# A change to a kernel

A Trainium2 kernel in Tile. Each change is traced through the code before it is run; then its result is given, and at the end why.

## The inputs

From the reference program:

~~~python
D_MODEL = 1024
BATCH = 1
SEQ = 512
DEPTH = 2
N_A = DEPTH // 2
N_B = DEPTH - N_A
CONV_WIDTH = 31
N_HEADS = 8
HEAD_DIM = 64
V_DIM = 2 * HEAD_DIM
QK_WIDTH = 2 * N_HEADS * HEAD_DIM
V_WIDTH = N_HEADS * V_DIM
N_BUCKETS = 32
MAX_DISTANCE = 128
Q_BLOCK = 128
N_EXPERTS = 16
N_GROUPS = 4
EXPERTS_PER_GROUP = N_EXPERTS // N_GROUPS
TOP_K = 2
D_EXPERT = 512
ALPHA = (2.0 * DEPTH) ** 0.25
BETA = (8.0 * DEPTH) ** -0.25
LN_EPS = 1e-5
kernel_name = "yoco_conformer_diffattn_grouped_moe"
_drawn_inputs = setup_inputs
def setup_inputs(seed: int = 0) -> dict:
    key = jax.random.key(seed)
    ks = jax.random.split(key, 32)
    nrm = jax.random.normal
    D, f32 = D_MODEL, jnp.float32
    w_kv_k = nrm(ks[9], (D, QK_WIDTH), f32) * D ** -0.5
    w_kv_v = nrm(ks[10], (D, V_WIDTH), f32) * D ** -0.5 * BETA
    return {
        "x": nrm(ks[0], (BATCH, SEQ, D), f32),
        "a_w_pw1": nrm(ks[1], (N_A, D, 2 * D), f32) * D ** -0.5,
        "a_b_pw1": 0.02 * nrm(ks[2], (N_A, 2 * D), f32),
        "a_w_dw": nrm(ks[3], (N_A, CONV_WIDTH, D), f32) * CONV_WIDTH ** -0.5,
        "a_b_dw": 0.02 * nrm(ks[4], (N_A, D), f32),
        "a_ln_g": 1.0 + 0.02 * nrm(ks[5], (N_A, D), f32),
        "a_ln_b": 0.02 * nrm(ks[6], (N_A, D), f32),
        "a_w_pw2": nrm(ks[7], (N_A, D, D), f32) * D ** -0.5 * BETA,
        "a_b_pw2": 0.02 * nrm(ks[8], (N_A, D), f32),
        "w_kv": jnp.concatenate([w_kv_k, w_kv_v], axis=1),
        "b_w_q": nrm(ks[11], (N_B, D, QK_WIDTH), f32) * D ** -0.5,
        "b_lambda": 0.1 * nrm(ks[12], (N_B, 4, HEAD_DIM), f32),
        "b_subln_g": 1.0 + 0.02 * nrm(ks[13], (N_B, V_DIM), f32),
        "b_w_o": nrm(ks[14], (N_B, V_WIDTH, D), f32) * V_WIDTH ** -0.5 * BETA,
        "rel_bias": 0.5 * nrm(ks[15], (N_BUCKETS, N_HEADS), f32),
        "ln_mix_g": 1.0 + 0.02 * nrm(ks[16], (DEPTH, D), f32),
        "ln_mix_b": 0.02 * nrm(ks[17], (DEPTH, D), f32),
        "ln_ffn_g": 1.0 + 0.02 * nrm(ks[18], (DEPTH, D), f32),
        "ln_ffn_b": 0.02 * nrm(ks[19], (DEPTH, D), f32),
        "router_w": nrm(ks[20], (D, N_EXPERTS), f32) * D ** -0.5,
        "router_bias": 0.01 * nrm(ks[21], (N_EXPERTS,), f32),
        "moe_w_gate": nrm(ks[22], (DEPTH, N_EXPERTS, D, D_EXPERT), f32) * D ** -0.5,
        "moe_w_up": nrm(ks[23], (DEPTH, N_EXPERTS, D, D_EXPERT), f32) * D ** -0.5,
        "moe_w_down": nrm(ks[24], (DEPTH, N_EXPERTS, D_EXPERT, D), f32) * D_EXPERT ** -0.5 * BETA,
    }
def setup_inputs(seed=0):
    import zlib
    import numpy as np
    out = dict(_drawn_inputs(seed))
    spreads = {}
    factors = {'a_b_pw1': 3.638, 'b_subln_g': 4.482}
    for name, (base, spread) in spreads.items():
        noise = np.random.default_rng([zlib.crc32(name.encode()), seed]).standard_normal(out[name].shape)
        drawn = base * np.exp(spread * noise) if base else spread * noise
        out[name] = __import__('jax').numpy.asarray(drawn.astype(out[name].dtype))
    for name, factor in factors.items():
        out[name] = (out[name] * factor).astype(out[name].dtype)
    return out
~~~

## The kernel

This version passes the check below. Parts that the changes do not touch are left out, as marked.

~~~python
import math
from contextlib import ExitStack
import numpy as np
import concourse.bass as bass
import concourse.tile as tile
from concourse import mybir
from concourse._compat import with_exitstack
F32 = mybir.dt.float32
F32R = mybir.dt.float32r
F16 = mybir.dt.float16
I32 = mybir.dt.int32
AF = mybir.ActivationFunctionType
ALU = mybir.AluOpType
AX = mybir.AxisListType
PSUM = bass.MemoryType.PSUM
DRAM = bass.MemoryType.DRAM
P = 128
D = 1024
T = 512
NT = T // P
KC = D // P
TAPS = 31
HEADS = 8
E = 16
NG = 4
F = 512
EPS = 1e-5
ALPHA = 4.0 ** 0.25
LAM0 = 0.8 - 0.6 * math.exp(-0.3 * 1)
BIG = 1.0e30
MAX_EXTRA = 7
RAW = 4
PE_CHUNKS = (5, 6, 7)
C_ID, C_TRI, C_IOTA, C_TID, C_REV, C_EXP, C_T16 = 0, 128, 256, 384, 388, 404, 420
C_W = 676
L_REL = 384
def shape_constants():
    c = np.zeros((P, C_W), np.float32)
    p = np.arange(P)
# ... lines 40 to 53 left out
    for i in range(L_REL):
        if rel[i] >= 0:
            oh[bucket[i], i] += 1
            oh[31, i] -= 1
        else:
            oh[32, i] = -BIG
    return c, oh
@with_exitstack
def trunk(ctx: ExitStack, tc, x, a_w_pw1, a_b_pw1, a_w_dw, a_b_dw, a_ln_g, a_ln_b, a_w_pw2, a_b_pw2,
          w_kv, b_w_q, b_lambda, b_subln_g, b_w_o, rel_bias,
          ln_mix_g, ln_mix_b, ln_ffn_g, ln_ffn_b,
          router_w, router_bias, moe_w_gate, moe_w_up, moe_w_down, cst, relhot, out):
    nc = tc.nc
    V, A, G, S, PE = nc.vector, nc.scalar, nc.gpsimd, nc.sync, nc.tensor
    uid = [0]
    def nm(s):
        uid[0] += 1
        return f"{s}_{uid[0]}"
    cp = ctx.enter_context(tc.tile_pool(name="cp", bufs=1))
    ring = ctx.enter_context(tc.tile_pool(name="ring", bufs=4))
    pst = ExitStack()
    psum = {}
    def psum_plan(**tags):
        pst.close()
        p = pst.enter_context(tc.tile_pool(name=nm("ps"), bufs=1, space=PSUM, reuse_waits="tile"))
        psum.clear()
        for t, n in tags.items():
            psum[t] = (p, n)
    dr = ctx.enter_context(tc.tile_pool(name="dr", bufs=1, space=DRAM))
    def pbank(tag, shape):
        p, n = psum[tag]
        return p.tile(shape, F32, tag=tag, name=nm(tag), bufs=n)
    def bank(shape):
        return pbank("mm", shape)
    def tbank(shape):
        return pbank("tp", shape)
    psum_plan(mm=6, tp=2)
    def piece(src, shape):
        raw = ring.tile(shape, F32, tag="raw", name=nm("raw"), bufs=RAW)
        if isinstance(src, (list, tuple)):
            for i, part in enumerate(src):
                S.dma_start(raw[:, i], part)
        else:
            S.dma_start(raw, src)
        hi = ring.tile(shape, F32R, tag="hi", name=nm("hi"))
        lo = ring.tile(shape, F32R, tag="lo", name=nm("lo"))
        A.activation(hi, raw, AF.Copy)
        V.tensor_tensor(lo, raw, hi.bitcast(F32), op=ALU.subtract)
        return hi, lo
    def split(hi, lo, src):
        A.activation(hi, src, AF.Copy)
        V.tensor_tensor(lo, src, hi.bitcast(F32), op=ALU.subtract)
    def dense_pieces(w, c0):
        v = w[:, c0:c0 + 512].rearrange("(h j p) c -> h p j c", h=2, p=P)
        return [piece(v[h], [P, 4, 512]) for h in range(2)]
    def mm3(acc, sh, sl, mh, ml, first, last):
        PE.matmul(acc, sh, mh, start=first, stop=False)
        PE.matmul(acc, sh, ml, start=False, stop=False)
        PE.matmul(acc, sl, mh, start=False, stop=last)
    xs = [dr.tile([T, D], F32, name=f"xs{i}") for i in range(3)]
    ys = [dr.tile([T, D], F32, name=f"ys{i}") for i in range(2)]
    brel = dr.tile([HEADS, P, L_REL], F32, name="brel")
    ident = cp.tile([P, P], F32, name="ident")
    A.dma_start(ident, cst[:, C_ID:C_ID + P])
    cs = cp.tile([P, C_W - P], F32, name="cs")
# ... lines 119 to 122 left out
    mhalf = cp.tile([P, 8], F32, name="mhalf")
    V.memset(mhalf, -0.5)
    ones = cp.tile([P, P], F32, name="ones")
    V.memset(ones, 1.0)
    ones16 = cp.tile([P, P], F16, name="ones16")
    V.memset(ones16, 1.0)
    tri16 = cp.tile([P, P], F16, name="tri16")
    V.tensor_copy(tri16, cs[:, C_TRI - P:C_TRI - P + P])
    iota1 = cp.tile([P, P], F16, name="iota1")
    V.tensor_copy(iota1, cs[:, C_IOTA - P:C_IOTA - P + P])
    tidp = cp.tile([P, NT], F16, name="tidp")
    V.tensor_scalar(tidp, tid, 1.0, None, op0=ALU.add)
    rw = cp.tile([P, KC, E], F32, name="rw")
    rb = cp.tile([P, E], F32, name="rb")
    def rstd_of(dst, var, n, scale=None):
        t = cp.tile([P, 8], F32, tag="rs_t", name=nm("rs_t"), bufs=4)
        if scale is None:
            V.tensor_scalar(t[:, :n], var, EPS, None, op0=ALU.add)
        else:
            V.tensor_scalar(t[:, :n], var, scale, EPS, op0=ALU.mult, op1=ALU.add)
        G.tensor_tensor(dst, t[:, :n], mhalf[:, :n], op=ALU.pow)
    def layer_norm(r, g_bc, b_bc):
        st = cp.tile([P, 2, 6], F32, tag="ln_st", name=nm("ln_st"), bufs=4)
        for h in range(2):
            V.bn_stats(st[:, h], r[:, h * 512:(h + 1) * 512])
        mv = cp.tile([P, 2], F32, tag="ln_mv", name=nm("ln_mv"), bufs=4)
        V.bn_aggr(mv, st)
        rs = cp.tile([P, 1], F32, tag="ln_rs", name=nm("ln_rs"), bufs=4)
        rstd_of(rs, mv[:, 1:2], 1)
        for h in range(2):
            c = slice(h * 512, (h + 1) * 512)
            V.scalar_tensor_tensor(r[:, c], r[:, c], mv[:, 0:1], g_bc[:, c], op0=ALU.subtract, op1=ALU.mult)
        for h in range(2):
            c = slice(h * 512, (h + 1) * 512)
            V.scalar_tensor_tensor(r[:, c], r[:, c], rs[:, 0:1], b_bc[:, c], op0=ALU.mult, op1=ALU.add)
    def vec_bc(pool, src, name):
        t = pool.tile([P, D], F32, name=nm(name), tag=name)
        S.dma_start(t, src[None, :].to_broadcast([P, D]))
        return t
    def transpose_tokens(dsts, src, strided):
        v = src.rearrange("t (p j) -> t j p", j=KC) if strided else src.rearrange("t (j p) -> t j p", p=P)
        for h in range(2):
            pt = tbank([P, 4, P])
            for j in range(4):
                PE.transpose(pt[:, j], v[:, 4 * h + j], ident)
            dsts(h, pt)
    def router_logits(lg, tb, xt, pool, bufs=2):
        rxT = pool.tile([P, KC, P], F32, tag="rxT", name=nm("rxT"), bufs=bufs)
        transpose_tokens(lambda h, pt: A.activation(rxT[:, 4 * h:4 * h + 4], pt, AF.Copy), xt, False)
        pl = tbank([P, E])
        for j in range(KC):
            PE.matmul(pl, rxT[:, j], rw[:, j], start=(j == 0), stop=(j == KC - 1))
        V.tensor_copy(lg[:, tb], pl)
    def t4(name, shape, dt=F32):
        return cp.tile(shape, dt, tag=name, name=nm(name))
    def route(lg):
        rev_b = rev[:, None, :].to_broadcast([P, NT, E])
        aff = t4("aff", [P, NT, E])
        A.activation(aff, lg, AF.Sigmoid)
        sel = t4("sel", [P, NT, E])
        V.tensor_tensor(sel, aff, rb[:, None, :].to_broadcast([P, NT, E]), op=ALU.add)
        s5 = sel.rearrange("p t (g a b) -> p (t g) a b", g=NG, a=2)
        mx = t4("gmx", [P, NT * NG, 2])
        mn = t4("gmn", [P, NT * NG, 2])
        V.tensor_tensor(mx, s5[:, :, :, 0], s5[:, :, :, 1], op=ALU.max)
        V.tensor_tensor(mn, s5[:, :, :, 0], s5[:, :, :, 1], op=ALU.min)
        q1 = t4("gq1", [P, NT * NG])
        q2 = t4("gq2", [P, NT * NG])
        q3 = t4("gq3", [P, NT * NG])
        V.tensor_tensor(q2, mx[:, :, 0], mx[:, :, 1], op=ALU.min)
        V.tensor_tensor(q3, mn[:, :, 0], mn[:, :, 1], op=ALU.max)
        V.tensor_tensor(q1, mx[:, :, 0], mx[:, :, 1], op=ALU.max)
        V.tensor_tensor(q2, q2, q3, op=ALU.max)
        V.tensor_tensor(q1, q1, q2, op=ALU.add)
        q1v = q1.rearrange("p (t g) -> p t g", g=NG)
        m1 = t4("gm1", [P, NT, 1])
        def first_hot(dst, key, revb, n, op):
            V.tensor_reduce(m1, key, axis=AX.X, op=ALU.max)
            V.tensor_tensor(dst, key, m1.to_broadcast([P, NT, n]), op=ALU.is_equal)
            V.tensor_tensor(dst, dst, revb, op=ALU.mult)
            V.tensor_reduce(m1, dst, axis=AX.X, op=ALU.max)
            V.tensor_tensor(dst, dst, m1.to_broadcast([P, NT, n]), op=op)
        gn = t4("gn", [P, NT, NG])
        first_hot(gn, q1v, rev[:, None, 0:NG].to_broadcast([P, NT, NG]), NG, ALU.not_equal)
        s4 = sel.rearrange("p t (g e) -> p t g e", g=NG)
        V.scalar_tensor_tensor(s4, gn[:, :, :, None].to_broadcast([P, NT, NG, 4]), -BIG, s4, op0=ALU.mult, op1=ALU.add)
        o1 = t4("o1", [P, NT, E])
        o2 = t4("o2", [P, NT, E])
        first_hot(o1, sel, rev_b, E, ALU.is_equal)
        V.scalar_tensor_tensor(sel, o1, -4.0 * BIG, sel, op0=ALU.mult, op1=ALU.add)
        first_hot(o2, sel, rev_b, E, ALU.is_equal)
        msk = t4("msk", [P, NT, E], F16)
        V.tensor_tensor(msk, o1, o2, op=ALU.add)
        pc = bank([P, NT + 1, E])
        PE.matmul(pc[:, 0:NT], tri16, msk, start=True, stop=False)
        for b in range(NT - 1):
            PE.matmul(pc[:, b + 1:NT], ones16, msk[:, b:b + 1].to_broadcast([P, NT - 1 - b, E]),
                      start=False, stop=(b == NT - 2))
        pos = t4("pos", [P, NT, E])
        V.scalar_tensor_tensor(pos, pc[:, 0:NT], 1.0, msk, op0=ALU.add, op1=ALU.mult)
        for b in range(NT):
            PE.matmul(pc[:, NT], ones16, msk[:, b], start=(b == 0), stop=(b == NT - 1))
        return dict(pos=pos, msk=msk, aff=aff, pc=pc, m1=m1, gt=o1)
    def route_gates(R):
        g, m1 = R["gt"], R["m1"]
        V.tensor_tensor(g, R["aff"], R["msk"], op=ALU.mult)
        V.tensor_reduce(m1, g, axis=AX.X, op=ALU.add)
        V.reciprocal(m1, m1)
        V.tensor_tensor(g, g, m1.to_broadcast([P, NT, E]), op=ALU.mult)
        gp = t4("gp", [P, NT, E, 3], F16)
        V.tensor_copy(gp[:, :, :, 0], g)
        for k in (1, 2):
            V.tensor_tensor(g, g, gp[:, :, :, k - 1], op=ALU.subtract)
            V.tensor_scalar(g, g, 4096.0, None, op0=ALU.mult)
            V.tensor_copy(gp[:, :, :, k], g)
        R["gp"] = gp
        cnt = t4("cnt", [P, E])
        V.tensor_copy(cnt, R["pc"][:, NT])
        nb = t4("nb", [P, E])
        nb2 = t4("nb2", [P, E])
        V.tensor_scalar(nb, cnt, float(P), None, op0=ALU.is_gt)
        for k in (2, 3):
            V.tensor_scalar(nb2, cnt, float(k * P), None, op0=ALU.is_gt)
            V.tensor_tensor(nb, nb, nb2, op=ALU.add)
        nx = t4("nx", [P, 1])
        V.tensor_reduce(nx, nb, axis=AX.X, op=ALU.add)
        nxi = t4("nxi", [P, 1], I32)
        V.tensor_copy(nxi, nx)
        R["nb"], R["nxi"] = nb, nxi
    def moe(l, R, xsrc, ydst):
        with ExitStack() as st:
            mp = st.enter_context(tc.tile_pool(name=f"moe{l}", bufs=2, reuse_waits="tile"))
            xg_bufs = [mp.tile([P, D], F32, name=f"xg{i}_{l}", tag=f"xg{i}", bufs=1) for i in range(3)]
            for t in xg_bufs:
                G.memset(t, 0.0)
            def onehot(pcol):
                oh = mp.tile([P, NT, P], F16, tag="oh", name=nm("oh"), bufs=3)
                V.tensor_tensor(oh, iota1[:, None, :].to_broadcast([P, NT, P]),
                                pcol.to_broadcast([P, NT, P]), op=ALU.is_equal)
                return oh
            def slot_rows(ips, n):
                pad = mp.tile([P, 4], F32, tag="pad", name=nm("pad"))
                V.tensor_scalar(pad[:, :n], ips, 0.0, 4096.0, op0=ALU.is_equal, op1=ALU.mult)
                ix = mp.tile([P, 4], I32, tag="ix", name=nm("ix"), bufs=8)
                V.scalar_tensor_tensor(ix[:, :n], ips, -1.0, pad[:, :n], op0=ALU.add, op1=ALU.add)
                return ix
            def slot_gates(gps, n):
                sg = mp.tile([P, 4], F32, tag="sgate", name=nm("sgate"), bufs=8)
                t = mp.tile([P, 4], F32, tag="sgt", name=nm("sgt"))
                V.tensor_scalar(t[:, :n], gps[:, :, 2], 2.0 ** -24, None, op0=ALU.mult)
                V.scalar_tensor_tensor(t[:, :n], gps[:, :, 1], 2.0 ** -12, t[:, :n], op0=ALU.mult, op1=ALU.add)
                V.tensor_tensor(sg[:, :n], t[:, :n], gps[:, :, 0], op=ALU.add)
                return sg
            def gather(ixcol, i):
                xg = xg_bufs[i % 3]
                G.indirect_dma_start(out=xg, out_offset=None, in_=xsrc[:, :],
                                     in_offset=bass.IndirectOffsetOnAxis(ap=ixcol, axis=0),
                                     bounds_check=T - 1, oob_is_err=False)
                return xg
            def transposed(xg):
                xh = mp.tile([P, KC, P], F32R, tag="xgh", name=nm("xgh"))
                xl = mp.tile([P, KC, P], F32R, tag="xgl", name=nm("xgl"))
                transpose_tokens(lambda h, pt: split(xh[:, 4 * h:4 * h + 4], xl[:, 4 * h:4 * h + 4], pt), xg, True)
                return xh, xl
            def halves_in(w):
                v = w.rearrange("(p j) f -> p j f", j=KC)
                return [piece(v[:, 4 * h:4 * h + 4], [P, 4, F]) for h in range(2)]
            def halves_out(w):
                v = w.rearrange("(p j) d -> p j d", j=4)
                return [piece(v[:, 2 * h:2 * h + 2], [P, 2, D]) for h in range(2)]
            def project(xh, xl, w):
                acc = bank([P, F])
                for h in range(2):
                    wh, wl = w[h]
                    for j in range(4):
                        k = 4 * h + j
                        mm3(acc, xh[:, k], xl[:, k], wh[:, j], wl[:, j], k == 0, k == KC - 1)
                return acc
            def expert(wg, wu, wd, xT, ixcol, gcol):
                xh, xl = xT
                g = project(xh, xl, halves_in(wg))
                sg = mp.tile([P, F], F32, tag="sg", name=nm("sg"))
                A.activation(sg, g, AF.Silu)
                u = project(xh, xl, halves_in(wu))
                hh = mp.tile([P, F], F32, tag="hh", name=nm("hh"))
                V.tensor_tensor(hh, sg, u, op=ALU.mult)
                hT = mp.tile([P, 4, P], F32R, tag="hTh", name=nm("hTh"))
                hL = mp.tile([P, 4, P], F32R, tag="hTl", name=nm("hTl"))
                hv = hh.rearrange("t (p j) -> t j p", j=4)
                pt = tbank([P, 4, P])
                for j in range(4):
                    PE.transpose(pt[:, j], hv[:, j], ident)
                split(hT, hL, pt)
                wdp = halves_out(wd)
                y = mp.tile([P, D], F32, tag="y", name=nm("y"))
# ... lines 318 to 325 left out
                for n in range(2):
                    A.activation(y[:, n * 512:(n + 1) * 512], accs[n], AF.Copy, scale=gcol)
                G.indirect_dma_start(out=ydst[:, :], out_offset=bass.IndirectOffsetOnAxis(ap=ixcol, axis=0),
                                     in_=y, in_offset=None, bounds_check=T - 1, oob_is_err=False,
                                     compute_op=ALU.add)
            rows, gate = {}, {}
            def find_rows(es, ohs):
                ips = tbank([P, len(es)])
                for k, e in enumerate(es):
                    ohs[e] = onehot(R["pos"][:, :, e:e + 1])
                    for b in range(NT):
                        PE.matmul(ips[:, k:k + 1], ohs[e][:, b], tidp[:, b:b + 1], start=(b == 0), stop=(b == NT - 1))
                t = slot_rows(ips, len(es))
                for k, e in enumerate(es):
                    rows[e] = t[:, k:k + 1]
            def find_gates(es, ohs):
                gps = tbank([P, len(es), 3])
                for k, e in enumerate(es):
                    for b in range(NT):
                        PE.matmul(gps[:, k], ohs[e][:, b], R["gp"][:, b, e], start=(b == 0), stop=(b == NT - 1))
                t = slot_gates(gps, len(es))
                for k, e in enumerate(es):
                    gate[e] = t[:, k:k + 1]
            xT, ohs = {}, {}
            find_rows([0], ohs)
            xT[0] = transposed(gather(rows[0], 0))
            find_rows([1], ohs)
            nxt = gather(rows[1], 1)
            route_gates(R)
            n_ovf = nc.values_load(R["nxi"][0:1, 0:1], min_val=0, max_val=MAX_EXTRA)
            find_gates([0, 1], ohs)
            def extra_block(j):
                def t(name, shape, dt=F32):
                    return mp.tile(shape, dt, tag=name, name=nm(name), bufs=1)
                nb = R["nb"]
                pre3 = t("pre3", [P, E, E])
                V.tensor_tensor(pre3, cs[:, C_T16 - P:C_T16 - P + E * E].rearrange("p (a b) -> p a b", a=E),
                                nb[:, None, :].to_broadcast([P, E, E]), op=ALU.mult)
                pre = t("pre", [P, E])
                V.tensor_reduce(pre, pre3, axis=AX.X, op=ALU.add)
                pin = t("pin", [P, E])
                V.tensor_tensor(pin, pre, nb, op=ALU.add)
                s1 = t("ovs1", [P, E])
                V.tensor_scalar(s1, pre, float(j), None, op0=ALU.is_le)
                hot = t("ovhot", [P, E])
                V.scalar_tensor_tensor(hot, pin, float(j), s1, op0=ALU.is_gt, op1=ALU.mult)
                ev = t("ovev", [P, 1])
                V.tensor_tensor(s1, hot, eidx, op=ALU.mult)
                V.tensor_reduce(ev, s1, axis=AX.X, op=ALU.add)
                ei = t("ovei", [P, 1], I32)
                V.tensor_copy(ei, ev)
                er = nc.values_load(ei[0:1, 0:1], engines=(mybir.EngineType.SP,), min_val=0, max_val=E - 1)
                V.tensor_scalar(s1, pre, -float(P), float(P * (j + 1)), op0=ALU.mult, op1=ALU.add)
                V.tensor_tensor(s1, s1, hot, op=ALU.mult)
                off = t("ovoff", [P, 1])
                V.tensor_reduce(off, s1, axis=AX.X, op=ALU.add)
                hot_b = hot[:, None, :].to_broadcast([P, NT, E])
                w3 = t("ovw3", [P, NT, E])
                pj = t("ovpj", [P, NT, 1])
                V.tensor_tensor(w3, R["pos"], hot_b, op=ALU.mult)
                V.tensor_reduce(pj, w3, axis=AX.X, op=ALU.add)
                V.tensor_scalar(pj, pj, off[:, 0:1], None, op0=ALU.subtract)
                gj = t("ovgj", [P, NT, 3], F16)
                gj32 = t("ovgj32", [P, NT, 3])
                for k in range(3):
                    V.tensor_tensor(w3, R["gp"][:, :, :, k], hot_b, op=ALU.mult)
                    V.tensor_reduce(gj32[:, :, k:k + 1], w3, axis=AX.X, op=ALU.add)
                V.tensor_copy(gj, gj32)
                oh = onehot(pj)
                ips = tbank([P, 1])
                gps = tbank([P, 1, 3])
                for b in range(NT):
                    PE.matmul(ips, oh[:, b], tidp[:, b:b + 1], start=(b == 0), stop=(b == NT - 1))
                for b in range(NT):
                    PE.matmul(gps[:, 0], oh[:, b], gj[:, b], start=(b == 0), stop=(b == NT - 1))
                ix = slot_rows(ips, 1)
                sg = slot_gates(gps, 1)
                xg = gather(ix[:, 0:1], E + j)
                return dict(er=er, ix=ix, sg=sg, xg=xg)
            def run_extra(j, blk):
                with tc.If(n_ovf > j):
                    if blk is None:
                        blk = extra_block(j)
                    def dyn(w):
                        return w[l, bass.ds(blk["er"], 1)].rearrange("o a b -> (o a) b")
                    expert(dyn(moe_w_gate), dyn(moe_w_up), dyn(moe_w_down), transposed(blk["xg"]),
                           blk["ix"][:, 0:1], blk["sg"][:, 0:1])
                    if j + 1 < MAX_EXTRA:
                        run_extra(j + 1, None)
            groups = {0: [2, 3], 1: [4, 5, 6, 7], 5: [8, 9, 10, 11], 9: [12, 13, 14, 15]}
            first = None
            for e in range(E):
                if e in groups:
                    find_rows(groups[e], ohs)
                    find_gates(groups[e], ohs)
                cur = nxt
                if e + 2 < E:
                    nxt = gather(rows[e + 2], e + 2)
                expert(moe_w_gate[l, e], moe_w_up[l, e], moe_w_down[l, e], xT[e], rows[e], gate[e])
                if e + 1 < E:
                    xT[e + 1] = transposed(cur)
                if e == E - 2:
                    first = extra_block(0)
            run_extra(0, first)
    def combine(pool, ysrc, tb, g_bc, b_bc):
        r = pool.tile([P, D], F32, tag="cr", name=nm("cr"), bufs=4)
        S.dma_start(r, ysrc[P * tb:P * (tb + 1)])
        layer_norm(r, g_bc, b_bc)
        return r
    def out_norm(l, st):
        p = st.enter_context(tc.tile_pool(name=f"on{l}", bufs=1, side="right", reuse_waits="tile"))
        return vec_bc(p, ln_ffn_g[l], f"gf{l}"), vec_bc(p, ln_ffn_b[l], f"bf{l}")
    sb0, sb1 = ExitStack(), ExitStack()
    w1 = a_w_pw1[0]
    w2 = a_w_pw2[0]
    with tc.tile_pool(name="m0", bufs=1) as m0:
        xt = [m0.tile([P, D], F32, name=f"xt{b}") for b in range(NT)]
        for b in range(NT):
            S.dma_start(xt[b], x[0, P * b:P * (b + 1)])
        xh = m0.tile([P, KC, T], F32R, tag="Ah", name="xh")
        xl = m0.tile([P, KC, T], F32R, tag="Al", name="xl")
        y = m0.tile([P, KC, T], F32, name="yconv")
        vt = cp.tile([P, 41], F32, name="vt")
        with tc.tile_pool(name="m0a", bufs=1) as ma:
            wT = ma.tile([P, KC, 32], F32, name="wT")
            A.dma_start(rw, router_w.rearrange("(j p) e -> p j e", p=P))
            A.dma_start(rb, router_bias[None, :].to_broadcast([P, E]))
            for b in range(NT):
                tsl = slice(P * b, P * (b + 1))
                transpose_tokens(lambda h, pt: split(xh[:, 4 * h:4 * h + 4, tsl], xl[:, 4 * h:4 * h + 4, tsl], pt),
                                 xt[b], False)
            h = ma.tile([P, KC, T + TAPS - 1], F32, name="hglu")
            G.memset(h[:, :, 0:TAPS - 1], 0.0)
            for half in range(2):
                wa = dense_pieces(w1, 512 * half)
                if half == 0:
                    vr = ring.tile([41, P], F32, tag="raw", name="vr", bufs=RAW)
# ... lines 463 to 467 left out
                    wr = ring.tile([TAPS, D], F32, tag="raw", name="wr", bufs=RAW)
# ... lines 469 to 472 left out
                    for q in range(2):
                        pt = tbank([P, 4, 32])
                        for j in range(4):
                            c = 4 * q + j
                            PE.transpose(pt[:, j, 0:TAPS], wr[:, c * P:(c + 1) * P], ident[0:TAPS, 0:TAPS])
                        V.tensor_copy(wT[:, 4 * q:4 * q + 4, 0:TAPS], pt[:, :, 0:TAPS])
                accs = []
                for cc in range(4):
                    acc = bank([P, T])
                    for k in range(KC):
                        wh, wl = wa[k // 4]
                        sl = slice(cc * P, (cc + 1) * P)
                        mm3(acc, wh[:, k % 4, sl], wl[:, k % 4, sl], xh[:, k], xl[:, k], k == 0, k == KC - 1)
                    accs.append(acc)
                wg = dense_pieces(w1, D + 512 * half)
                for cc in range(4):
                    c = 4 * half + cc
# ... lines 490 to 494 left out
                    sg = ma.tile([P, T], F32, tag="sig", name=nm("sig"), bufs=1)
                    A.activation(sg, acc, AF.Sigmoid, bias=vt[:, 8 + c:9 + c])
                    V.scalar_tensor_tensor(h[:, c, TAPS - 1:], accs[cc], vt[:, c:c + 1], sg,
                                           op0=ALU.add, op1=ALU.mult)
            bp2 = vec_bc(m0, a_b_pw2[0], "bp2")
            for b in range(NT):
                A.activation(xt[b], xt[b], AF.Copy, scale=ALPHA)
                G.tensor_tensor(xt[b], xt[b], bp2, op=ALU.add)
            wTh = ma.tile([P, KC, 32], F32R, name="wTh")
            wTl = ma.tile([P, KC, 32], F32R, name="wTl")
            split(wTh[:, :, 0:TAPS], wTl[:, :, 0:TAPS], wT[:, :, 0:TAPS])
            for c in PE_CHUNKS:
                hh = ma.tile([P, T + 30], F32R, tag="hh", name=nm("hh"))
                hl = ma.tile([P, T + 30], F32R, tag="hl", name=nm("hl"))
                split(hh, hl, h[:, c])
                acc = bank([P, T])
                for q in range(2):
                    n = 16 - q
                    dg = []
                    for tag, w in (("hi", wTh), ("lo", wTl)):
                        d = ring.tile([P, 16, P], F32R, tag=tag, name=nm("dg"))
                        G.affine_select(d[:, 0:n], w.bitcast(F32)[:, c, 16 * q:16 * q + n, None].to_broadcast([P, n, P]),
                                        pattern=[[0, n], [-1, P]], compare_op=ALU.is_equal, fill=0.0, base=0,
                                        channel_multiplier=1)
                        dg.append(d)
                    for i in range(n):
                        w = 16 * q + i
                        mm3(acc, dg[0][:, i], dg[1][:, i], hh[:, w:w + T], hl[:, w:w + T], w == 0, w == TAPS - 1)
                A.activation(y[:, c], acc, AF.Identity, bias=vt[:, 16 + c:17 + c])
            for c in range(KC):
                if c not in PE_CHUNKS:
                    V.tensor_scalar(y[:, c], h[:, c, 0:T], wT[:, c, 0:1], vt[:, 16 + c:17 + c],
                                    op0=ALU.mult, op1=ALU.add)
                    for w in range(1, TAPS):
                        V.scalar_tensor_tensor(y[:, c], h[:, c, w:w + T], wT[:, c, w:w + 1], y[:, c],
                                               op0=ALU.mult, op1=ALU.add)
        with tc.tile_pool(name="m0b", bufs=1, reuse_waits="tile") as mb:
            w2p = [dense_pieces(w2, 512 * n) for n in range(2)]
            g0 = vec_bc(mb, ln_mix_g[0], "g0")
            b0 = vec_bc(mb, ln_mix_b[0], "b0")
            st = cp.tile([P, NT, 2, 6], F32, name="cst6")
            for hf in range(2):
                for b in range(NT):
                    pt = tbank([P, 4, P])
                    for j in range(4):
                        PE.transpose(pt[:, j], y[:, 4 * hf + j, P * b:P * (b + 1)], ident)
                    V.bn_stats(st[:, b, hf], pt)
            mv = cp.tile([P, NT, 2], F32, name="cmv")
            for b in range(NT):
                V.bn_aggr(mv[:, b], st[:, b])
            rs = cp.tile([P, NT], F32, name="crs")
            rstd_of(rs, mv[:, :, 1], NT)
            pm = bank([P, T])
            pr = bank([P, T])
            for dst, col in ((pm, mv[:, :, 0:1]), (pr, rs[:, :, None])):
                dm = mb.tile([P, NT, P], F32, tag="dm", name=nm("dm"), bufs=1)
                V.tensor_tensor(dm, ident[:, None, :].to_broadcast([P, NT, P]), col.to_broadcast([P, NT, P]), op=ALU.mult)
                PE.matmul(dst, ones, dm.rearrange("p a b -> p (a b)"), start=True, stop=True)
            sh = m0.tile([P, KC, T], F32R, tag="Ah", name="sh")
            sl_ = m0.tile([P, KC, T], F32R, tag="Al", name="sl")
            lg = cp.tile([P, NT, E], F32, tag="lg", name=nm("lg"))
            def pw2(acc, b, n, k):
                wh, wl = w2p[n][k // 4]
                tsl = slice(P * b, P * (b + 1))
                mm3(acc, sh[:, k, tsl], sl_[:, k, tsl], wh[:, k % 4], wl[:, k % 4], k == 0, k == KC - 1)
            early = {(b, n): bank([P, 512]) for b in range(2) for n in range(2)}
            for c in range(KC):
                V.tensor_tensor(y[:, c], y[:, c], pm, op=ALU.subtract)
                V.tensor_tensor(y[:, c], y[:, c], pr, op=ALU.mult)
                A.activation(y[:, c], y[:, c], AF.Silu, scale=vt[:, 24 + c:25 + c], bias=vt[:, 32 + c:33 + c])
                split(sh[:, c], sl_[:, c], y[:, c])
                for b, n in early:
                    pw2(early[b, n], b, n, c)
            for b in range(NT):
                tsl = slice(P * b, P * (b + 1))
                for n in range(2):
                    if b < 2:
                        acc = early[b, n]
                    else:
                        acc = bank([P, 512])
                        for k in range(KC):
# ... lines 576 to 578 left out
                layer_norm(xt[b], g0, b0)
                S.dma_start(xs[0][tsl], xt[b])
                router_logits(lg, b, xt[b], mb, 1)
                A.activation(xt[b], xt[b], AF.Copy, scale=ALPHA)
                S.dma_start(ys[0][tsl], xt[b])
            rel = mb.tile([33, HEADS], F32, name="rel")
            V.memset(rel, 1.0)
            A.dma_start(rel[0:32], rel_bias)
            rh = mb.tile([33, L_REL], F32, name="rh")
            A.dma_start(rh, relhot)
            for h in range(HEADS):
                rbc = mb.tile([33, P], F32, tag="rbc", name=nm("rbc"), bufs=2)
# ... lines 591 to 593 left out
                bb = mb.tile([P, L_REL], F32, tag="bb", name=nm("bb"), bufs=2)
                V.tensor_copy(bb, pb)
                S.dma_start(brel[h], bb)
            lam4 = mb.tile([P, 4, 64], F32, name="lam4")
            A.dma_start(lam4, b_lambda[0][None, :, :].to_broadcast([P, 4, 64]))
            lj = mb.tile([P, 64], F32, name="lj")
            l2 = cp.tile([P, 2], F32, name="l2")
# ... lines 601 to 604 left out
            nlam = cp.tile([P, 1], F32, name="nlam")
            V.tensor_tensor(nlam, l2[:, 1:2], l2[:, 0:1], op=ALU.subtract)
            V.tensor_scalar(nlam, nlam, -LAM0, None, op0=ALU.add)
            sub = cp.tile([P, 1], F32, name="sub")
            V.tensor_scalar(sub, vt[:, 40:41], 1.0 - LAM0, None, op0=ALU.mult)
            R = route(lg)
    moe(0, R, xs[0], ys[0])
    with ExitStack() as st:
        xst = ExitStack()
        xp = xst.enter_context(tc.tile_pool(name="m1x", bufs=1, side="right", reuse_waits="tile"))
        xh = xp.tile([P, KC, T], F32R, name="xh1")
        xl = xp.tile([P, KC, T], F32R, name="xl1")
        gf, bf = out_norm(0, sb0)
        with tc.tile_pool(name="cmb0", bufs=1, reuse_waits="tile") as cb:
            for b in range(NT):
                tsl = slice(P * b, P * (b + 1))
                r = combine(cb, ys[0], b, gf, bf)
                S.dma_start(xs[1][tsl], r)
                transpose_tokens(lambda h, pt: split(xh[:, 4 * h:4 * h + 4, tsl], xl[:, 4 * h:4 * h + 4, tsl], pt),
                                 r, False)
        sb0.close()
        at = st.enter_context(tc.tile_pool(name="m1a", bufs=1, reuse_waits="tile"))
        vv = at.tile([P, NT, D], F32, name="vv")
        ob = at.tile([P, NT, HEADS, P], F32, name="ob")
        bias = at.tile([P, HEADS, 2 * P], F32, name="bias")
        br = brel[:, :, :]
        S.dma_start(bias, bass.AP(tensor=br.tensor, offset=br.offset + P - 1,
                                  ap=[[L_REL - 1, P], [L_REL * P, HEADS], [1, 2 * P]]))
        psum_plan(sc=2, po=1, tp=1, mm=2)
        def value_proj(n):
            wv = dense_pieces(w_kv, D + 512 * n)
            for b in range(NT):
                tsl = slice(P * b, P * (b + 1))
                acc = bank([P, 512])
                for k in range(KC):
                    wh, wl = wv[k // 4]
                    mm3(acc, xh[:, k, tsl], xl[:, k, tsl], wh[:, k % 4], wl[:, k % 4], k == 0, k == KC - 1)
                A.activation(vv[:, b, 512 * n:512 * (n + 1)], acc, AF.Copy)
                yield
        pair = {}
        def qk_proj(j):
            for name, w, sc in (("kT", w_kv[:, 0:D], 1.0), ("qT", b_w_q[0], 0.125)):
                dst = at.tile([P, 2, T], F32, tag=name, name=nm(name), bufs=2)
                pair[name, j] = dst
                wk = w.rearrange("(k p) (m c) -> m p k c", p=P, m=2)
                wh, wl = piece([wk[m][:, :, P * j:P * (j + 1)] for m in range(2)], [P, 2, KC, P])
                for m in range(2):
                    acc = bank([P, T])
                    for k in range(KC):
                        mm3(acc, wh[:, m, k], wl[:, m, k], xh[:, k], xl[:, k], k == 0, k == KC - 1)
                    A.activation(dst[:, m], acc, AF.Copy, scale=sc)
                    yield
        row = {}
        def scores(i, h):
            tsl = slice(P * i, P * (i + 1))
            nk = P * (i + 1)
            nbias = min(nk, 2 * P)
# ... lines 662 to 664 left out
            for m in range(2):
                PE.matmul(sc[:, m, 0:nk], qT[bp:bp + 64, m, tsl], kT[bp:bp + 64, m, 0:nk], start=True, stop=True)
            V.tensor_tensor(sc[:, :, nk - nbias:nk], sc[:, :, nk - nbias:nk],
                            bias[:, h:h + 1, 2 * P - nbias:2 * P].to_broadcast([P, 2, nbias]), op=ALU.add)
            ng = cp.tile([P, 2], F32, tag="ng", name=nm("ng"), bufs=4)
            V.tensor_reduce(ng, sc[:, :, 0:nk], axis=AX.X, op=ALU.max, negate=True)
            sm = cp.tile([P, 2], F32, tag="sm", name=nm("sm"), bufs=4)
            pp = []
            for m in range(2):
                p = at.tile([P, T], F32, tag=f"p{m}", name=nm("p"), bufs=2)
                A.activation(p[:, 0:nk], sc[:, m, 0:nk], AF.Exp, bias=ng[:, m:m + 1], accum_out=sm[:, m:m + 1])
                pp.append(p)
            rr = cp.tile([P, 2], F32, tag="rr", name=nm("rr"), bufs=8)
            V.reciprocal(rr, sm)
            cf = cp.tile([P, 1], F32, tag="cf", name=nm("cf"), bufs=4)
# ... lines 680 to 683 left out
        def turn(i, h):
            u = row[i, h]
            pt = tbank([P, 4, P])
            for kb in range(i + 1):
                PE.transpose(pt[:, kb], u["p"][:, P * kb:P * (kb + 1)], ident)
            aT = at.tile([P, 4, P], F32, tag="aT", name=nm("aT"), bufs=2)
            A.activation(aT[:, 0:i + 1], pt[:, 0:i + 1], AF.Copy)
            u["aT"] = aT
        def values(i, h):
# ... lines 693 to 698 left out
            if h % 2 == 1:
                o2 = ob[:, i, h - 1:h + 1]
                for k in range(2):
                    A.activation(o2[:, k], po[:, k], AF.Copy, scale=row[i, h - 1 + k]["rr"][:, 0:1])
                ss = cp.tile([P, 2], F32, tag="ss", name=nm("ss"), bufs=4)
                for k in range(2):
                    junk = at.tile([P, P], F32, tag="junk", name=nm("junk"), bufs=2)
                    A.activation(junk, o2[:, k], AF.Square, accum_out=ss[:, k:k + 1])
                fs = cp.tile([P, 2], F32, tag="fs", name=nm("fs"), bufs=4)
                rstd_of(fs, ss, 2, scale=1.0 / P)
                V.tensor_tensor(o2, o2, fs[:, :, None].to_broadcast([P, 2, P]), op=ALU.mult)
        def attend(j, filler):
            units = [(i, h) for i in reversed(range(NT)) for h in (2 * j, 2 * j + 1)]
            n = len(units)
            for s in range(n + 2):
                if s < n:
                    scores(*units[s])
                if 0 <= s - 1 < n:
                    turn(*units[s - 1])
                if s >= 2:
                    values(*units[s - 2])
                    yield units[s - 2]
                if filler and next(filler[0], "end") == "end":
                    filler.pop(0)
            while filler:
                for _ in filler.pop(0):
                    pass
        def drain(gen):
            for _ in gen:
                pass
        def then(*gens):
            for g in gens:
                yield from g
        drain(value_proj(0))
        drain(qk_proj(0))
        drain(attend(0, [then(value_proj(1), qk_proj(1))]))
        drain(attend(1, [qk_proj(2)]))
        drain(attend(2, [qk_proj(3)]))
        xst.close()
        ot = st.enter_context(tc.tile_pool(name="m1o", bufs=1, side="right", reuse_waits="tile"))
        g1 = vec_bc(ot, ln_mix_g[1], "g1")
        b1 = vec_bc(ot, ln_mix_b[1], "b1")
        wo = [dense_pieces(b_w_o[0], 512 * n) for n in range(2)]
        lg = cp.tile([P, NT, E], F32, tag="lg", name=nm("lg"))
        def close_row(i):
            tsl = slice(P * i, P * (i + 1))
            xr = ot.tile([P, D], F32, tag="xr1", name=nm("xr1"), bufs=2)
            S.dma_start(xr, xs[1][tsl])
            oh_ = ot.tile([P, KC, P], F32R, tag="oTh", name=nm("oTh"), bufs=1)
            ol_ = ot.tile([P, KC, P], F32R, tag="oTl", name=nm("oTl"), bufs=1)
            def osplit(h, pt):
                d = slice(4 * h, 4 * h + 4)
                A.activation(oh_[:, d], pt, AF.Copy, scale=sub[:, 0:1])
                V.scalar_tensor_tensor(ol_[:, d], pt, sub[:, 0:1], oh_[:, d].bitcast(F32),
                                       op0=ALU.mult, op1=ALU.subtract)
            transpose_tokens(osplit, ob[:, i].rearrange("t h d -> t (h d)"), False)
            yield
            for n in range(2):
                acc = bank([P, 512])
                for k in range(KC):
                    wh, wl = wo[n][k // 4]
                    mm3(acc, oh_[:, k], ol_[:, k], wh[:, k % 4], wl[:, k % 4], k == 0, k == KC - 1)
                c = slice(512 * n, 512 * (n + 1))
                V.scalar_tensor_tensor(xr[:, c], xr[:, c], ALPHA, acc, op0=ALU.mult, op1=ALU.add)
                yield
            layer_norm(xr, g1, b1)
            S.dma_start(xs[2][tsl], xr)
            router_logits(lg, i, xr, ot, 1)
            A.activation(xr, xr, AF.Copy, scale=ALPHA)
            S.dma_start(ys[1][tsl], xr)
        rows = []
        for i, h in attend(3, rows):
            if h == HEADS - 1:
                rows.append(close_row(i))
        psum_plan(mm=6, tp=2)
        R = route(lg)
    gf, bf = out_norm(1, sb1)
    moe(1, R, xs[2], ys[1])
    with tc.tile_pool(name="cmb1", bufs=1, reuse_waits="tile") as cb:
        for b in range(NT):
            r = combine(cb, ys[1], b, gf, bf)
            S.dma_start(out[0, P * b:P * (b + 1)], r)
    sb1.close()
    pst.close()
_INS = ["x", "a_w_pw1", "a_b_pw1", "a_w_dw", "a_b_dw", "a_ln_g", "a_ln_b", "a_w_pw2", "a_b_pw2",
        "w_kv", "b_w_q", "b_lambda", "b_subln_g", "b_w_o", "rel_bias",
        "ln_mix_g", "ln_mix_b", "ln_ffn_g", "ln_ffn_b",
        "router_w", "router_bias", "moe_w_gate", "moe_w_up", "moe_w_down"]
def kernel(**inputs):
    import concourse.bacc as bacc
    from concourse.bass_utils import run_bass_kernel_spmd
    nc = bacc.Bacc("TRN2", target_bir_lowering=False, num_devices=1)
    arrays, args = {}, []
    cst, relhot = shape_constants()
    for name in _INS + ["cst", "relhot"]:
        a = np.ascontiguousarray({"cst": cst, "relhot": relhot}[name] if name in ("cst", "relhot") else inputs[name])
        arrays[f"in_{name}"] = a
        args.append(nc.dram_tensor(f"in_{name}", a.shape, mybir.dt.from_np(a.dtype), kind="ExternalInput").ap())
    args.append(nc.dram_tensor("out", (1, T, D), F32, kind="ExternalOutput").ap())
    with tile.TileContext(nc) as tc:
        trunk(tc, *args)
    r = run_bass_kernel_spmd(nc, [arrays], core_ids=[0])
    return r.results[0]["out"]
~~~

## The check

Each version is built for the chip and then run in the instruction-level simulator with its race detector on. The run must end, and the outputs must be finite and agree with the reference within bounds. A version can fail by a data race, a semaphore race, a deadlock, NaN or inf, wrong values, a read of memory that it has not written, or a refusal by the build. The simulator fills memory that was never written with NaN and refuses most reads of bytes that still belong to an earlier tile. Tile gives a tile its slot at its first write; tiles of one tag take their slots in the order in which the code first writes them, while other ready work may be reordered; a deadlock over slots is found when the kernel is built.

## Change 1, to the kernel above

~~~diff
--- before.py
+++ after.py
@@ -11,6 +11,7 @@
 I32 = mybir.dt.int32
 AF = mybir.ActivationFunctionType
 ALU = mybir.AluOpType
+ET = mybir.EngineType
 AX = mybir.AxisListType
 PSUM = bass.MemoryType.PSUM
 DRAM = bass.MemoryType.DRAM
@@ -30,6 +31,7 @@
 BIG = 1.0e30
 MAX_EXTRA = 7
 RAW = 4
+SPLITS = 2
 PE_CHUNKS = (5, 6, 7)
 C_ID, C_TRI, C_IOTA, C_TID, C_REV, C_EXP, C_T16 = 0, 128, 256, 384, 388, 404, 420
 C_W = 676
@@ -88,24 +90,36 @@
     def tbank(shape):
         return pbank("tp", shape)
     psum_plan(mm=6, tp=2)
-    def piece(src, shape):
-        raw = ring.tile(shape, F32, tag="raw", name=nm("raw"), bufs=RAW)
+    spare = []
+    nxt = {}
+    queue = [S]
+    def load(src, shape):
+        if spare and uid[0] % 2:
+            raw = spare[-1].tile(shape, F32, tag="raw", name=nm("raw"), bufs=RAW)
+        else:
+            raw = ring.tile(shape, F32, tag="raw", name=nm("raw"), bufs=RAW)
         if isinstance(src, (list, tuple)):
             for i, part in enumerate(src):
-                S.dma_start(raw[:, i], part)
+                queue[-1].dma_start(raw[:, i], part)
         else:
-            S.dma_start(raw, src)
+            queue[-1].dma_start(raw, src)
+        return raw
+    def parts(raw):
+        shape = list(raw.shape)
         hi = ring.tile(shape, F32R, tag="hi", name=nm("hi"))
         lo = ring.tile(shape, F32R, tag="lo", name=nm("lo"))
-        A.activation(hi, raw, AF.Copy)
-        V.tensor_tensor(lo, raw, hi.bitcast(F32), op=ALU.subtract)
+        n = shape[1] // SPLITS
+        for i in range(SPLITS):
+            split(hi[:, i * n:(i + 1) * n], lo[:, i * n:(i + 1) * n], raw[:, i * n:(i + 1) * n])
         return hi, lo
+    def piece(src, shape):
+        return parts(load(src, shape))
     def split(hi, lo, src):
         A.activation(hi, src, AF.Copy)
         V.tensor_tensor(lo, src, hi.bitcast(F32), op=ALU.subtract)
-    def dense_pieces(w, c0):
+    def dense_pieces(w, c0, get=piece):
         v = w[:, c0:c0 + 512].rearrange("(h j p) c -> h p j c", h=2, p=P)
-        return [piece(v[h], [P, 4, 512]) for h in range(2)]
+        return [get(v[h], [P, 4, 512]) for h in range(2)]
     def mm3(acc, sh, sl, mh, ml, first, last):
         PE.matmul(acc, sh, mh, start=first, stop=False)
         PE.matmul(acc, sh, ml, start=False, stop=False)
@@ -249,9 +263,11 @@
         nxi = t4("nxi", [P, 1], I32)
         V.tensor_copy(nxi, nx)
         R["nb"], R["nxi"] = nb, nxi
-    def moe(l, R, xsrc, ydst):
+    def moe(l, R, xsrc, ydst, ahead):
         with ExitStack() as st:
             mp = st.enter_context(tc.tile_pool(name=f"moe{l}", bufs=2, reuse_waits="tile"))
+            spare.append(st.enter_context(tc.tile_pool(name=f"raw{l}", bufs=1, reuse_waits="tile")))
+            st.callback(spare.pop)
             xg_bufs = [mp.tile([P, D], F32, name=f"xg{i}_{l}", tag=f"xg{i}", bufs=1) for i in range(3)]
             for t in xg_bufs:
                 G.memset(t, 0.0)
@@ -352,7 +368,8 @@
             find_rows([1], ohs)
             nxt = gather(rows[1], 1)
             route_gates(R)
-            n_ovf = nc.values_load(R["nxi"][0:1, 0:1], min_val=0, max_val=MAX_EXTRA)
+            n_ovf = nc.values_load(R["nxi"][0:1, 0:1], min_val=0,
+                                   max_val=MAX_EXTRA)
             find_gates([0, 1], ohs)
             def extra_block(j):
                 def t(name, shape, dt=F32):
@@ -374,7 +391,7 @@
                 V.tensor_reduce(ev, s1, axis=AX.X, op=ALU.add)
                 ei = t("ovei", [P, 1], I32)
                 V.tensor_copy(ei, ev)
-                er = nc.values_load(ei[0:1, 0:1], engines=(mybir.EngineType.SP,), min_val=0, max_val=E - 1)
+                er = nc.values_load(ei[0:1, 0:1], engines=(ET.SP,), min_val=0, max_val=E - 1)
                 V.tensor_scalar(s1, pre, -float(P), float(P * (j + 1)), op0=ALU.mult, op1=ALU.add)
                 V.tensor_tensor(s1, s1, hot, op=ALU.mult)
                 off = t("ovoff", [P, 1])
@@ -426,14 +443,15 @@
                     xT[e + 1] = transposed(cur)
                 if e == E - 2:
                     first = extra_block(0)
+            ahead()
             run_extra(0, first)
     def combine(pool, ysrc, tb, g_bc, b_bc):
         r = pool.tile([P, D], F32, tag="cr", name=nm("cr"), bufs=4)
-        S.dma_start(r, ysrc[P * tb:P * (tb + 1)])
+        nxt["load"] = S.dma_start(r, ysrc[P * tb:P * (tb + 1)])
         layer_norm(r, g_bc, b_bc)
         return r
     def out_norm(l, st):
-        p = st.enter_context(tc.tile_pool(name=f"on{l}", bufs=1, side="right", reuse_waits="tile"))
+        p = st.enter_context(tc.tile_pool(name=f"on{l}", bufs=1, reuse_waits="tile"))
         return vec_bc(p, ln_ffn_g[l], f"gf{l}"), vec_bc(p, ln_ffn_b[l], f"bf{l}")
     sb0, sb1 = ExitStack(), ExitStack()
     w1 = a_w_pw1[0]
@@ -521,11 +539,12 @@
                         w = 16 * q + i
                         mm3(acc, dg[0][:, i], dg[1][:, i], hh[:, w:w + T], hl[:, w:w + T], w == 0, w == TAPS - 1)
                 A.activation(y[:, c], acc, AF.Identity, bias=vt[:, 16 + c:17 + c])
-            for c in range(KC):
-                if c not in PE_CHUNKS:
+            for cs_ in ((0, 1), (2, 3, 4)):
+                for c in cs_:
                     V.tensor_scalar(y[:, c], h[:, c, 0:T], wT[:, c, 0:1], vt[:, 16 + c:17 + c],
                                     op0=ALU.mult, op1=ALU.add)
-                    for w in range(1, TAPS):
+                for w in range(1, TAPS):
+                    for c in cs_:
                         V.scalar_tensor_tensor(y[:, c], h[:, c, w:w + T], wT[:, c, w:w + 1], y[:, c],
                                                op0=ALU.mult, op1=ALU.add)
         with tc.tile_pool(name="m0b", bufs=1, reuse_waits="tile") as mb:
@@ -608,13 +627,17 @@
             sub = cp.tile([P, 1], F32, name="sub")
             V.tensor_scalar(sub, vt[:, 40:41], 1.0 - LAM0, None, op0=ALU.mult)
             R = route(lg)
-    moe(0, R, xs[0], ys[0])
+    def ahead0():
+        spare_, spare[:] = list(spare), []
+        pass
+        spare[:] = spare_
+    gf, bf = out_norm(0, sb0)
+    moe(0, R, xs[0], ys[0], ahead0)
     with ExitStack() as st:
         xst = ExitStack()
         xp = xst.enter_context(tc.tile_pool(name="m1x", bufs=1, side="right", reuse_waits="tile"))
         xh = xp.tile([P, KC, T], F32R, name="xh1")
         xl = xp.tile([P, KC, T], F32R, name="xl1")
-        gf, bf = out_norm(0, sb0)
         with tc.tile_pool(name="cmb0", bufs=1, reuse_waits="tile") as cb:
             for b in range(NT):
                 tsl = slice(P * b, P * (b + 1))
@@ -729,8 +752,9 @@
         def then(*gens):
             for g in gens:
                 yield from g
-        drain(value_proj(0))
-        drain(qk_proj(0))
+        with tc.issue_after(nxt["load"].ins):
+            drain(value_proj(0))
+            drain(qk_proj(0))
         drain(attend(0, [then(value_proj(1), qk_proj(1))]))
         drain(attend(1, [qk_proj(2)]))
         drain(attend(2, [qk_proj(3)]))
@@ -740,18 +764,19 @@
         b1 = vec_bc(ot, ln_mix_b[1], "b1")
         wo = [dense_pieces(b_w_o[0], 512 * n) for n in range(2)]
         lg = cp.tile([P, NT, E], F32, tag="lg", name=nm("lg"))
+        late = []
         def close_row(i):
             tsl = slice(P * i, P * (i + 1))
-            xr = ot.tile([P, D], F32, tag="xr1", name=nm("xr1"), bufs=2)
-            S.dma_start(xr, xs[1][tsl])
-            oh_ = ot.tile([P, KC, P], F32R, tag="oTh", name=nm("oTh"), bufs=1)
-            ol_ = ot.tile([P, KC, P], F32R, tag="oTl", name=nm("oTl"), bufs=1)
+            oh_ = ot.tile([P, KC, P], F32R, tag="oTh", name=nm("oTh"), bufs=2)
+            ol_ = ot.tile([P, KC, P], F32R, tag="oTl", name=nm("oTl"), bufs=2)
+            xr = ob[:, i].rearrange("t h d -> t (h d)")
             def osplit(h, pt):
                 d = slice(4 * h, 4 * h + 4)
                 A.activation(oh_[:, d], pt, AF.Copy, scale=sub[:, 0:1])
                 V.scalar_tensor_tensor(ol_[:, d], pt, sub[:, 0:1], oh_[:, d].bitcast(F32),
                                        op0=ALU.mult, op1=ALU.subtract)
-            transpose_tokens(osplit, ob[:, i].rearrange("t h d -> t (h d)"), False)
+            transpose_tokens(osplit, xr, False)
+            S.dma_start(xr, xs[1][tsl])
             yield
             for n in range(2):
                 acc = bank([P, 512])
@@ -760,20 +785,26 @@
                     mm3(acc, oh_[:, k], ol_[:, k], wh[:, k % 4], wl[:, k % 4], k == 0, k == KC - 1)
                 c = slice(512 * n, 512 * (n + 1))
                 V.scalar_tensor_tensor(xr[:, c], xr[:, c], ALPHA, acc, op0=ALU.mult, op1=ALU.add)
-                yield
+                if n == 0:
+                    yield
             layer_norm(xr, g1, b1)
             S.dma_start(xs[2][tsl], xr)
-            router_logits(lg, i, xr, ot, 1)
-            A.activation(xr, xr, AF.Copy, scale=ALPHA)
-            S.dma_start(ys[1][tsl], xr)
+            if late:
+                late.pop()()
+            def finish():
+                router_logits(lg, i, xr, ot, 1)
+                A.activation(xr, xr, AF.Copy, scale=ALPHA)
+                S.dma_start(ys[1][tsl], xr)
+            late.append(finish)
         rows = []
         for i, h in attend(3, rows):
             if h == HEADS - 1:
                 rows.append(close_row(i))
+        late.pop()()
         psum_plan(mm=6, tp=2)
         R = route(lg)
     gf, bf = out_norm(1, sb1)
-    moe(1, R, xs[2], ys[1])
+    moe(1, R, xs[2], ys[1], lambda: None)
     with tc.tile_pool(name="cmb1", bufs=1, reuse_waits="tile") as cb:
         for b in range(NT):
             r = combine(cb, ys[1], b, gf, bf)
~~~

### Trace

1. The diff, hunk by hunk.
 - `ET` and `SPLITS = 2` are new constants.
 - `piece` becomes `load` plus `parts`. `load` may take the raw tile from `spare[-1]`, tag `raw`, and issues on `queue[-1]`. `parts` splits in two along dim 1. `nxt = {}` is new, and `dense_pieces` gains `get`.
 - `moe` takes `ahead`, opens pool `raw{l}`, pushes it on `spare` and pops it by callback. The `values_load` edits are spelling only.
 - `combine` stores its DMA in `nxt["load"]`; `out_norm` loses `side="right"`.
 - The conv taps are interleaved over chunks (0,1) and (2,3,4).
 - `out_norm(0, sb0)` moves before `moe(0)`; `ahead0` is new.
 - The first projections are traced under `tc.issue_after`.
 - `close_row` uses `ob[:, i]` as `xr`, has two `oTh`/`oTl` buffers, and defers the router into `finish`.

2. Names. `parts` calls `split`, defined below it; the lookup happens at call time, and the first call comes after `split` exists. `moe` assigns `nxt = gather(...)`; is the outer dict overwritten? That assignment makes `nxt` local to `moe`, while `combine` uses the trunk's dict. `combine` runs four times before `nxt["load"].ins` is read, so the key exists. In `ahead0`, `list(spare)` is evaluated before the slice assignment empties the list, and the last line restores it. The callback then pops the one entry.

3. Shapes in `parts`. Dense and input weights are [128,4,512], n = 2: slices 0:2 and 2:4. Output weights are [128,2,1024] and qk weights [128,2,8,128], n = 1: 0:1 and 1:2. Every element of `hi` and `lo` is written once. The small `vr`/`wr` tiles do not pass through `parts`. `hi` is written by ScalarE and read by VectorE within each half, dependencies Tile tracks.

4. Raw slots. Parity of `uid[0]` selects a pool. Could two rings stall against each other? Each raw tile is released by its own two splits, which need only a `hi` and a `lo` slot. Those are freed by matmuls of earlier pieces. Take a middle expert: gate pieces use two hi slots, up pieces two, and the first down piece reuses gate's after its matmuls. Those matmuls need neither the down piece nor its raw tile, so no cycle arises whichever pool supplied it. Within the overflow `If` the same order holds.

5. Space in `moe`, in bytes per partition.
 - `ring`: raw, hi, lo, 4 x 8192 each = 98304.
 - `cp`, rounding tiles to 32: constants and router weights 4640; rstd/LN temporaries 640; `vt`, stats, `lg`, lambda pieces 800; attention scalars 896; routing tiles 2592. Sum 9568.
 - `moe`: xg 12288, oh 3072, small slot tiles 640, xgh/xgl 16384, sg/hh/hTh/hTl 16384, y 8192, extra-block tiles 1760. Sum 58720.
 - `on`: 8192. `raw`: 4 x 8192 = 32768.
 Total: 98304 + 9568 + 58720 + 8192 + 32768 = 207552. The Trainium skill puts the usable partition at about 208 KiB, so about 5,300 bytes remain. Unprinted lines of `expert` could allocate something; the printed names there, `accs`, `y`, `wdp`, show no further need. The printed total fits.

6. Attention space. `m1o` gains 8192 for the second `oTh`/`oTl` and loses 8192 of `xr1`, so it does not grow.

7. Pool nesting. `on0` now opens on the left before `moe0`; `raw0` and `moe0` close inside `moe`, `cmb0` opens and closes, then `sb0.close()`, then `m1a` opens. Left order stays last-in first-out. `m1x` alone is on the right until `xst.close()`. For layer 1, `on1` opens after the attention stack has closed, then `moe1`, `cmb1`, then `sb1.close()`. `gf`/`bf` are written by `vec_bc` before `combine` reads them, and live through it.

8. Conv. `PE_CHUNKS` supplies 5, 6, 7; the two tuples supply 0 to 4, exactly the complement. For each chunk tap 0 initialises `y[:, c]`, then taps 1 to 30 add in ascending order: the same sum per chunk.

9. `issue_after`. The anchor is row 3's load of `ys[0]` on SP. Does it depend on anything in the block? It needs the completed `ys[0]` and a `cr` slot; four slots for four rows means no wait there. Block loads on SP (`raw` pieces) follow it. Nothing before the anchor waits on those pieces, as the value projection is traced later. No cycle appears. The anchor is obtained as `.ins` on the DMA's return value, an attribute the printed code does not otherwise exercise.

10. `ob` reused as the residual row. Is it overwritten while still needed? `close_row(i)` is appended only after `attend` yields `(i, 7)`, so heads 0 to 7 of row i are already traced. First trip is i = 3: `transpose_tokens(osplit, xr, False)` reads the row, then `S.dma_start(xr, xs[1][tsl])` overwrites it. Tile tracks this write-after-read on the tile `ob`, so the DMA waits on the transposes. `osplit` reads PSUM, not `ob`. Later `values` write rows 2, 1, 0, other byte ranges. The rearranged view is [128,1024] contiguous, legal for the DMA and the slices. `xs[1]` was written in the combine stage.

11. `late`. Row 3: list empty, appends finish(3). Row 2: after its norm and store, pops finish(3), appends finish(2). Row 1 pops 2; row 0 pops 1 and appends 0. `attend`'s `while filler` drains row 0 before the loop ends, so `late.pop()()` finds finish(0), and it runs before `psum_plan` replaces the pool. All four `lg[:, tb]` slices are written before `route(lg)`. Each closure holds its own `i` and `xr`. `layer_norm`'s result stays in the separate `ob` row until its `finish` scales it and stores `ys[1]`.

12. PSUM under the `tp=1`, `mm=2` plan. In `finish` the two transpose tiles and `pl` take the single `tp` slot in turn. Each is evacuated by an instruction that needs no later `tp` tile: the `rxT` copies need only the previous row's logits matmuls, and `pl` waits on a copied `rxT`. In `close_row` one accumulator is live at a time. Removing the last `yield` only alters interleaving.

13. Weighing. No fault was met. The riskiest new access is the DMA into `ob[:, i]`, closed by its position after `transpose_tokens(osplit, xr, False)` with tracked dependencies. Next is the 207552-byte total, which leaves about 5,300 bytes. The forecast is a pass, with residual doubt on space and on `issue_after`.

Verdict before the run: it passes the check (chance of passing: 84 in 100).

### Result

The version passed the check.

## Why change 1 passed

A near version deadlocked:

~~~text
DeadlockException: Deadlock detected!
Tile raw_783_4766 (needed by I-4749, BassTileConditionalBlock from kernel.py::423) is waiting for a slot of tag 'raw' of pool 'ring' (bufs=4); only 2 of that tag's slots are held (by raw_777_4745, raw_778_4747), but this control-flow block can't start until as many are free as its body uses.
If the tiles on a line above must be live at the same time, raise bufs= for their tag or give some of them another tag.
  line 829, in kernel: with tile.TileContext(nc) as tc:
~~~

From that version to this one:

~~~diff
--- before.py
+++ after.py
@@ -30,5 +30,5 @@
 LAM0 = 0.8 - 0.6 * math.exp(-0.3 * 1)
 BIG = 1.0e30
-MAX_EXTRA = 1
+MAX_EXTRA = 7
 RAW = 4
 SPLITS = 2
@@ -630,5 +630,5 @@
     def ahead0():
         spare_, spare[:] = list(spare), []
-        nxt["wv"] = dense_pieces(w_kv, D, load)
+        pass
         spare[:] = spare_
     gf, bf = out_norm(0, sb0)
@@ -656,5 +656,5 @@
         psum_plan(sc=2, po=1, tp=1, mm=2)
         def value_proj(n):
-            wv = dense_pieces(w_kv, D + 512 * n) if n else [parts(r) for r in nxt["wv"]]
+            wv = dense_pieces(w_kv, D + 512 * n)
             for b in range(NT):
                 tsl = slice(P * b, P * (b + 1))
~~~

`ahead()` runs just before `run_extra(0, first)`, whose body is one `tc.If` block. The message states the builder's rule: a control-flow block cannot start until as many slots of a tag are free as its body uses. Any raw tile that is written before the block but read only after it is therefore subtracted from that supply.

In the near version `ahead0` ran `nxt["wv"] = dense_pieces(w_kv, D, load)`. With `spare` emptied, both `load` calls took slots of `ring`. Their release needed `[parts(r) for r in nxt["wv"]]` in `value_proj(0)`, which the code writes after the block. The message reports two of the four slots held while the conditional block waits. The holders, `raw_777` and `raw_778`, bear consecutive numbers; a `piece` also numbers its `hi` and `lo`, so they are two bare `load` calls, which only that line makes.

The passing version has `pass` there, and `value_proj` calls `dense_pieces(w_kv, D + 512 * n)` with the default `get=piece`. So `piece` returns `parts(load(src, shape))`: each raw tile is read by its splits at once, and no raw tile has a reader on the far side of the `If`. All four `ring` slots can fall free before the block.

The other line that differs, `MAX_EXTRA = 7` in place of 1, nests more `expert` calls in the block, so its body uses no fewer raw slots and that line does not remove the fault. `SPLITS` and the pool parity do not alter this, as every raw tile that `load` fills still ends with its own splits.

On a chip. No chip run of this version is shown, and a pass in the simulator leaves that open.

The trace in hindsight. Step 4 comes nearest to the cause: each raw tile "is released by its own two splits". It then passes over the `If` with "the same order holds" and never asks whether a raw tile is held when the block must start; `pass` in `ahead0` closes that. Steps 2 and 9 read `ahead0` and the value projection without that question.

Step 5's sums recount to 207552 and about 5,300, but rest partly on the left-out lines of `expert`. The result settles the doubts on space and on `issue_after`.

To carry over. When a change prefetches tiles ahead of a `tc.If` block, check whether their last reader comes after the block, and whether the slots left in that tag cover what the block's body uses.
